# A change to a kernel

A Trainium2 kernel in Tile. Each change is traced through the code before it is run; then its result is given, and at the end why.

## The inputs

From the reference program:

~~~python
D_MODEL = 1024
BATCH = 1
SEQ = 256
DEPTH = 2
GRID_W = 64
CTX_LEN = 256
HEAD_DIM = 64
N_MIXERS = 4
GROUP_W = D_MODEL // N_MIXERS
HEADS = GROUP_W // HEAD_DIM
KV_HEADS_A = HEADS // 2
KV_HEADS_D = HEADS // 2
DIFF_DIM = HEAD_DIM // 2
WINDOW = 128
BLOCK_Q = 128
NA_ROWS = 8
NA_COLS = 16
ROPE_BASE = 10000.0
N_EXPERTS = 16
N_EXPERT_GROUPS = 4
EXPERTS_PER_GROUP = N_EXPERTS // N_EXPERT_GROUPS
TOP_K = 2
D_EXPERT = D_MODEL // 2
MOE_BLOCK = 256
ADA_CHUNKS = 6
EPS = 1e-6
NEG = -1e30
F32 = jnp.float32
COL_SIZES = (HEADS * HEAD_DIM, KV_HEADS_A * HEAD_DIM, KV_HEADS_A * HEAD_DIM,
             HEADS * HEAD_DIM, HEADS * HEAD_DIM, HEADS * HEAD_DIM,
             HEADS * 2 * DIFF_DIM, HEADS * 2 * DIFF_DIM, HEADS * HEAD_DIM,
             HEADS * HEAD_DIM, KV_HEADS_D * HEAD_DIM, KV_HEADS_D * HEAD_DIM)
D_IN = sum(COL_SIZES)
kernel_name = "hybrid_headgroup_diffusion_moe_trunk"
_drawn_inputs = setup_inputs
def setup_inputs(seed: int = 0) -> dict:
    key = jax.random.key(seed)
    ks = jax.random.split(key, 23)
    D = D_MODEL
    def nrm(k, shape, s):
        return jax.random.normal(k, shape, jnp.float32) * s
    def gain(k, shape):
        return 1.0 + 0.02 * jax.random.normal(k, shape, jnp.float32)
    return {
        "x": nrm(ks[0], (BATCH, SEQ, D), 1.0),
        "c": nrm(ks[1], (BATCH, D), 1.0),
        "ctx": nrm(ks[2], (BATCH, CTX_LEN, D), 1.0),
        "c_ctx": nrm(ks[3], (D,), 1.0),
        "ada_w": nrm(ks[4], (DEPTH, D, ADA_CHUNKS * D), 0.25 * D ** -0.5),
        "ada_b": nrm(ks[5], (DEPTH, ADA_CHUNKS * D), 0.02),
        "norm_mix_g": gain(ks[6], (DEPTH, D)),
        "norm_ffn_g": gain(ks[7], (DEPTH, D)),
        "w_in": nrm(ks[8], (DEPTH, D, D_IN), D ** -0.5),
        "qk_g_win": gain(ks[9], (DEPTH, 2, HEAD_DIM)),
        "qk_g_na": gain(ks[10], (DEPTH, 2, HEAD_DIM)),
        "qk_g_diff": gain(ks[11], (DEPTH, 2, DIFF_DIM)),
        "qk_g_gqa": gain(ks[12], (DEPTH, 2, HEAD_DIM)),
        "sink_win": nrm(ks[13], (DEPTH, HEADS), 0.5),
        "rpb_na": nrm(ks[14], (DEPTH, HEADS, 2 * NA_ROWS - 1, 2 * NA_COLS - 1), 0.1),
        "lambda_diff": nrm(ks[15], (DEPTH, 4, DIFF_DIM), 0.1),
        "out_gain": gain(ks[16], (DEPTH, D)),
        "w_out": nrm(ks[17], (DEPTH, D, D), D ** -0.5),
        "router_w": nrm(ks[18], (D, N_EXPERTS), D ** -0.5),
        "router_b": nrm(ks[19], (N_EXPERTS,), 0.01),
        "w_gate": nrm(ks[20], (DEPTH, N_EXPERTS, D, D_EXPERT), D ** -0.5),
        "w_up": nrm(ks[21], (DEPTH, N_EXPERTS, D, D_EXPERT), D ** -0.5),
        "w_down": nrm(ks[22], (DEPTH, N_EXPERTS, D_EXPERT, D), D_EXPERT ** -0.5),
    }
def setup_inputs(seed=0):
    import zlib
    import numpy as np
    out = dict(_drawn_inputs(seed))
    spreads = {}
    factors = {'norm_mix_g': 5.553,
     'norm_ffn_g': 3.436,
     'qk_g_win': 8.0,
     'qk_g_na': 8.0,
     'qk_g_diff': 8.0,
     'qk_g_gqa': 8.0,
     'sink_win': 8.0,
     'rpb_na': 6.792,
     'lambda_diff': 4.655,
     'out_gain': 8.0}
    for name, (base, spread) in spreads.items():
        noise = np.random.default_rng([zlib.crc32(name.encode()), seed]).standard_normal(out[name].shape)
        drawn = base * np.exp(spread * noise) if base else spread * noise
        out[name] = __import__('jax').numpy.asarray(drawn.astype(out[name].dtype))
    for name, factor in factors.items():
        out[name] = (out[name] * factor).astype(out[name].dtype)
    return out
~~~

## The kernel

This version passes the check below. Parts that the changes do not touch are left out, as marked.

~~~python
import math
from contextlib import ExitStack, nullcontext
import numpy as np
import concourse.bass as bass
import concourse.tile as tile
from concourse import mybir
from concourse.ap import dram_disjoint_views
from concourse.masks import make_identity
F32 = mybir.dt.float32
F32R = mybir.dt.float32r
F16 = mybir.dt.float16
BF16 = mybir.dt.bfloat16
# ... lines 13 to 16 left out
D = 1024
L = 2
# ... lines 19 to 21 left out
NE = 16
# ... lines 23 to 36 left out
GROUPS = ("C", "B", "A", "D")
CHUNKS = dict(A=("Aq", "Akv"), B=("Bq", "Bk", "Bv"), C=("Cq", "Ck", "Cv"), D=("Dq", "Dkv"))
ADAN = (0, 3, 5, 5, 4, 4, 5, 5, 4, 5)
CH = dict(Aq=0, Akv=256, Bq=512, Bk=768, Bv=1024, Cq=1280, Ck=1536, Cv=1792, Dq=2048, Dkv=2304)
YC = dict(A=0, B=2, C=4, D=6)
def body(tc, a, dbg=None):
    nc = tc.nc
    ctx = ExitStack()
    V, S, G, PE = nc.vector, nc.scalar, nc.gpsimd, nc.tensor
    def pool(name, bufs=1, space=None, stack=None, side=None):
        kw = {} if space is None else dict(space=space)
        if side is not None:
# ... lines 49 to 75 left out
    def add_ring(pl, tag, order):
        rings[tag] = pl
        for i in range(len(order)):
            pl.tile([128, 2048], F32, name=f"w{tag}{i}", bufs=1)
        slots_free.extend((tag, i) for i in order)
# ... lines 81 to 90 left out
    def stream(out, in_):
        with tc.issue_after(state["dma"]) if state["dma"] is not None else nullcontext():
# ... lines 93 to 106 left out
    def next_w(nm):
        if not issued:
            pump()
        n, tag, t = issued.pop(0)
        assert n == nm, (n, nm)
        used.append(tag)
        return t
    def done_w(n=1):
        for _ in range(n):
            slots_free.append(used.pop(0))
        pump()
    ada_q = []
    def jobs_ada(n):
        for _ in range(n):
            l, cg, k = ada_q.pop(0)
            jobs.append((f"ada{l}{cg}", 2048, a["ada_w"][l, 128 * k:128 * k + 128, 2048 * cg:2048 * cg + 2048]))
    for l in range(L):
# ... lines 124 to 127 left out
    order = [nm for g in GROUPS for nm in CHUNKS[g]]
    def job_in(l, nm):
        jobs.append((f"in{l}{nm}", 256, a["w_in"][l, :, CH[nm]:CH[nm] + 256]))
    for l in range(L):
        if l == 0:
            job_in(0, order[0])
# ... lines 134 to 137 left out
        for i, nm in enumerate(order):
# ... lines 139 to 145 left out
        for e in range(NE + 1):
            for hk in range(2):
                for nm in ("w_gate", "w_up"):
                    if e < NE:
# ... lines 150 to 171 left out
    X = {}
    def load_X(p, src, ts, dma):
        xx = p.tile([128, len(ts), D], F32, name=f"x{ts[0]}")
        for i, t in enumerate(ts):
            X[t] = xx[:, i]
            dma(X[t], src[128 * t:128 * t + 128])
# ... lines 178 to 243 left out
    modT = [const.tile([128, 2, 32], F32, name=f"modT{l}") for l in range(L)]
    amd = dram.tile([32, 512], F32, name="amd")
    acur = {}
    def ada_step(scr):
# ... lines 248 to 255 left out
        w = next_w(f"ada{l}{cg}")
# ... lines 257 to 259 left out
        done_w()
# ... lines 261 to 274 left out
    def ada_block(j, scr):
        pa = psum(("ada", "o")[j % 2])
        with tc.high_priority(200):
            for h in range(2):
                w = next_w(f"blk{j}")
# ... lines 280 to 282 left out
                done_w()
# ... lines 284 to 318 left out
    def lambdas(l):
# ... lines 320 to 323 left out
        V.tensor_reduce(lamt[:, 0:2], t, axis=AX.X, op=OP.add)
# ... lines 325 to 328 left out
    def stat(t, scr):
        ss = small.tile([128, 2], F32, name="ss")
        junk = scr.tile([128, 512], F32, name="z", bufs=2).bitcast(BF16)
        S.activation(junk, X[t], AF.Square, accum_out=ss[:, 0:1])
        rsqrt(ss[:, 1:2], ss[:, 0:1], D)
        return ss[:, 1:2]
    def make_hT(l, hTh, hTl, scr, ready):
        gs = small.tile([128, 2, 8], F32, name="gs", bufs=1)
        for s in range(2):
            xns = []
            for t in (2 * s, 2 * s + 1):
                ready(t)
                r = stat(t, scr)
                xn = scr.tile([128, D], F32, name="xn", bufs=4)
                V.tensor_scalar(xn, X[t], r, None, op0=OP.mult)
# ... lines 344 to 369 left out
    def split_w(nm, pl, tag, bufs):
        w = next_w(nm)
# ... lines 372 to 379 left out
        done_w()
        return wp
    def products(acc, hT, wp, t, ks, first=True, last=True):
        hh, hl = hT
# ... lines 384 to 388 left out
    def begin(hT, scr, ws):
        hTh, hTl = hT
        gs = small.tile([128, 2, 8], F32, name="gs", bufs=1)
        xns = []
        def norm(t):
            r = stat(t, scr)
            xn = scr.tile([128, D], F32, name="xn", bufs=4)
            V.tensor_scalar(xn, X[t], r, None, op0=OP.mult)
            xns.append(xn)
        nm = order[0]
        wp = split_w(f"in0{nm}", ws, "ws", 5)
        pp = [psum("mm") for _ in range(2)]
        accs = [pp[t // 2][:, 256 * (t % 2):256 * (t % 2) + 256] for t in range(4)]
        for kp in range(4):
# ... lines 403 to 423 left out
            for t in range(4):
                products(accs[t], hT, wp, t, range(2 * kp, 2 * kp + 2), t % 2 == 0, t % 2 == 1)
# ... lines 426 to 428 left out
    class Mixer:
# ... lines 430 to 434 left out
        def project(self, nm, tiles, done):
            l = self.l
            begun = self.begun.pop(nm, None)
            if begun is None:
                with prefer(l, -70, 0):
                    wp = split_w(f"in{l}{nm}", self.ws, "ws", 5)
            n = ADAN[order.index(nm)] if l == 0 else 0
            for i, t in enumerate(tiles):
                if begun is None:
                    acc = psum_x("mm", l, 3)[:, 0:256]
                    products(acc, self.hT, wp, t, range(8))
# ... lines 446 to 449 left out
                if later is not None:
                    self.pending.append(later)
                for _ in range(n * (i + 1) // len(tiles) - n * i // len(tiles)):
# ... lines 453 to 456 left out
        def heads(self, nm, g, nh, d, rope, isq, v=None):
# ... lines 458 to 464 left out
            dst = [self.st.tile([128, 4, nq], F32R, name=tag, bufs=self.nst[tag]) for _ in range(units // 4)]
            def done(t, acc):
# ... lines 467 to 471 left out
                V.tensor_reduce(ss[:, :nh], sq.rearrange("p (h d) -> p h d", d=d), axis=AX.X, op=OP.add)
                if v is not None:
# ... lines 474 to 548 left out
        def soft(self, s, t, k0, key, h, z, scale=-1.0):
# ... lines 550 to 561 left out
            V.tensor_reduce(nm[:, 0:1], s[:, k0:512], axis=AX.X, op=OP.min)
# ... lines 563 to 576 left out
        def attend(self, key, st):
# ... lines 578 to 586 left out
            for j in range(2):
                PTs = [self.sm.tile([128, 4, 256], F32, name="PT", bufs=self.nPT) for _ in range(2)]
# ... lines 589 to 652 left out
        def out_pass(self, keys, w, ts, gate, scr, eng):
            for t in ts:
                for h in range(2):
# ... lines 656 to 662 left out
                    x = X[t][:, 512 * h:512 * h + 512]
                    eng.tensor_add(x, x, z)
                yield t
    h2d = [dram.tile([512 - 256 * l, D], F32, name=f"h2d{l}") for l in range(L)]
    yd = [dram.tile([1024 - 512 * l, D], F32, name=f"yd{l}") for l in range(L)]
    x1d = dram.tile([256, D], F32, name="x1d")
    class Moe:
        order = staticmethod(pinned)
        def __init__(self, l, tiles, pers, scr):
            self.l, self.tiles, self.scr = l, tiles, scr
            nt = self.nt = len(tiles)
            CAP = self.CAP = CAPS[l]
            self.tiles_m = 4 if CAP > 64 else 2
            self.posm = pers.tile([128, nt, NE], F32, name="posm")
# ... lines 677 to 699 left out
        def persistent(self, pers):
            nt, CAP = self.nt, self.CAP
            self.wts = pers.tile([128, nt, 2], F32, name="wts")
            self.idx_g = pers.tile([CAP, NE], I32, name="idxg")
            self.idx64 = pers.tile([128, NE], I32, name="idx64")
            self.idx32 = pers.tile([128, NE], I32, name="idx32") if CAP > 64 else None
            self.idv = pers.tile([128, nt, NE, 2], F16, name="idv")
            self.isl = pers.tile([128, 2, 2, NE], F32, name="isl")
            self.ydv = dram_disjoint_views(yd[self.l][:, :], 2 * NE)
            self.gb, self.sb = {}, {}
            l, scr = self.l, self.scr
            nfg = scr.tile([128, D], F32, name="h2", bufs=3)
            nc.scalar.dma_start(nfg, bass.AP(tensor=a["norm_ffn_g"].tensor, offset=a["norm_ffn_g"].offset + l * D,
                                             ap=[[0, 128], [1, D]]))
            for s in range(2):
                gb = self.gb[s] = scr.tile([128, D], F32, name=f"gb{s}")
                sb = self.sb[s] = scr.tile([128, D], F32, name=f"sb{s}")
# ... lines 717 to 719 left out
        def keep(self, i, t, r, ex):
            h2 = self.scr.tile([128, D], F32, name="h2", bufs=3)
            nc.scalar.activation(h2, X[t], AF.Copy, scale=r)
# ... lines 723 to 725 left out
        def token_tile(self, t):
# ... lines 727 to 730 left out
            for hk in range(2):
                pt = psum("tr").rearrange("p (q n) -> p q n", n=128)
                for k in range(4):
                    PE.transpose(pt[:, k], X[t][:, 512 * hk + 128 * k:512 * hk + 128 * k + 128], ident)
# ... lines 735 to 747 left out
        def route(self):
# ... lines 749 to 756 left out
            def rank(src, g, nm):
# ... lines 758 to 762 left out
                V.tensor_reduce(rk, d, axis=AX.X, op=OP.add)
# ... lines 764 to 768 left out
            V.tensor_reduce(gsc, sel4, axis=AX.X, op=OP.add)
# ... lines 770 to 778 left out
            if self.late is not None:
# ... lines 780 to 788 left out
        def tables(self, oh, M, pp):
# ... lines 790 to 797 left out
            def rest():
                V.tensor_mul(wv, oh, score.unsqueeze(1).to_broadcast([128, 2, nt, 16]))
                V.tensor_reduce(w2, wv, axis=AX.X, op=OP.add)
                V.tensor_add(wsum, w2[:, 0], w2[:, 1])
                V.reciprocal(wsum, wsum)
                V.tensor_mul(self.wts.rearrange("p t k -> p k t"), w2, wsum.unsqueeze(1).to_broadcast([128, 2, nt]))
                V.tensor_reduce(self.mx[:, 0:1], pp[:, n16:n16 + 16], axis=AX.X, op=OP.max)
                V.tensor_copy(self.mxi, self.mx[0:1, 0:1])
            self.rest = rest
        def slot_batch(self, e0, n, bank="o"):
# ... lines 808 to 816 left out
            def spread():
                pr = psum("S")
                self.order(PE.matmul(pr[:, 0:n], lhsT=C["rep64"][:CAP], rhs=dd[:CAP, :n], start=True, stop=True))
                V.tensor_scalar(self.idx64[:, c4], pr[:, 0:n], 2.0, C["half"][:, 0:1], op0=OP.mult, op1=OP.add)
                if CAP > 64:
                    self.order(PE.matmul(pr[:, 8:8 + n], lhsT=C["rep32"][:CAP], rhs=dd[:CAP, :n], start=True, stop=True))
# ... lines 823 to 827 left out
        def start(self):
            spread = self.slot_batch(0, 2)
            self.gsl = []
            for i in range(2):
                gt = t4k.tile([128, D], F32, name="t4k", bufs=4)
# ... lines 833 to 835 left out
            spread()
            self.slot_batch(2, 2, "S")()
        def slots(self, n, pos_ap, idv_ap, p_i, scr):
            nt = self.nt
            for i in range(nt):
                o_ = scr.tile([128, 128], F16, name="ohs", bufs=16)
                V.tensor_scalar(o_[:, :n], iot1[:, :n], pos_ap(i), None, op0=OP.is_equal)
                self.order(PE.matmul(p_i, lhsT=o_[:, :n], rhs=idv_ap(i), start=i == 0, stop=i == nt - 1))
        def gather(self, gt, ix):
            G.indirect_dma_start(out=gt, out_offset=None, in_=h2d[self.l][:, :],
                                 in_offset=bass.IndirectOffsetOnAxis(ap=ix, axis=0),
                                 bounds_check=128 * self.nt - 1, oob_is_err=False)
        def scatter(self, ix, y, parts, view=None):
            yo = yd[self.l] if view is None else self.ydv[view]
            G.indirect_dma_start(out=yo.rearrange("r (h n) -> (r h) n", h=parts),
                                 out_offset=bass.IndirectOffsetOnAxis(ap=ix, axis=0),
                                 in_=y, in_offset=None, bounds_check=256 * self.nt * parts - 1, oob_is_err=False)
        def to_xT(self, gt, n):
            xT = self.p2.tile([128, 8, 128], F32, name="xT", bufs=2)[:, :, :n]
            for hk in range(2):
                pt = psum("tr").rearrange("p (q n) -> p q n", n=128)
                for k in range(4):
                    self.order(PE.transpose(pt[:, k, :n], gt[:n, 512 * hk + 128 * k:512 * hk + 128 * k + 128], ident[:n, :n]))
                evac(xT[:, 4 * hk:4 * hk + 4], pt[:, :, :n], every=2)
            return xT
        def tokens(self, e):
            xT = self.to_xT(self.gsl[e % 2], self.CAP)
            if e + 2 < NE:
                self.gather(self.gsl[e % 2][:self.CAP], self.idx_g[:, e + 2:e + 3])
            return xT
        def first(self, e, between=None):
            l, CAP = self.l, self.CAP
            xT = self.xt.pop(e)
            pa = psum("mm")
            pb = psum(("ada", "o")[e % 2]) if CAP > 64 else None
            for hk in range(2):
                w = [next_w(f"e{l}"), next_w(f"e{l}")]
                for k in range(4):
                    for c in range(self.tiles_m):
                        m = 128 // self.tiles_m
                        t = c % (64 // m)
                        self.order(PE.matmul(pa[m * c:m * c + m], lhsT=xT[:, 4 * hk + k, m * t:m * t + m],
                                             rhs=w[m * c // 64][:, k], start=hk == 0 and k == 0, stop=hk == 1 and k == 3))
                if CAP > 64:
                    for k in range(4):
                        for c in range(4):
                            self.order(PE.matmul(pb[32 * c:32 * c + 32, 0:256], lhsT=xT[:, 4 * hk + k, 64:96],
                                                 rhs=w[c // 2][:, k, 256 * (c % 2):256 * (c % 2) + 256],
                                                 start=hk == 0 and k == 0, stop=hk == 1 and k == 3))
                done_w(2)
                if hk == 0 and between is not None:
                    between()
            return pa, pb
        def tk(self):
            t = t4k.tile([128, D], F32, name="t4k", bufs=4)
            self.sg2 = t[64:128, 0:256]
            return t[0:64, 0:512], t[0:64, 512:1024]
        def wide(self):
            t = t4k.tile([128, D], F32, name="t4k", bufs=4)
            return t[:, 0:512], t[:, 512:1024]
        def hidden(self, pa, pb):
            p2 = self.p2
            sg, h = self.tk()
            S.activation(sg, pa[0:64], AF.Silu)
            V.tensor_mul(h, sg, pa[64:128])
            pt = psum("tr").rearrange("p (q n) -> p q n", n=64)
            n = 4
            for k in range(4):
                self.order(PE.transpose(pt[:, k], h[:, 128 * k:128 * k + 128], ident[0:64, 0:64]))
            if pb is not None:
                h2 = p2.tile([64, 256], F32, name="hh2", bufs=2)
                S.activation(self.sg2, pb[0:64, 0:256], AF.Silu)
                V.tensor_mul(h2, self.sg2, pb[64:128, 0:256])
                for k in range(2):
                    self.order(PE.transpose(pt[:, 4 + k], h2[:, 128 * k:128 * k + 128], ident[0:64, 0:64]))
                n = 6
            hT = p2.tile([128, 8 if self.CAP > 64 else 4, 64], F32, name="hT", bufs=2 if self.CAP > 64 else 1)
            S.activation(hT[:, :n], pt[:, :n], AF.Copy)
            self.hT = hT
        def second(self, e):
# ... lines 916 to 923 stand in the diff
                        m = 128 // self.tiles_m
# ... lines 925 to 938 stand in the diff
            for i, h in ((0, slice(0, 512)), (1, slice(512, 768)))[:2 if self.CAP > 64 else 1]:
                S.activation(g[:, h], self.g5[1][:, h], AF.Copy, scale=self.isl[:, i, 1, e:e + 1])
                V.scalar_tensor_tensor(g[:, h], self.g5[0][:, h], self.isl[:, i, 0, e:e + 1], g[:, h],
                                       op0=OP.mult, op1=OP.add)
            return g
        def store(self, e, py, py2):
            p2 = self.p2
            g = self.gates(e)
            y = p2.tile([128, 512], F32, name="y", bufs=2)
            V.tensor_mul(y, py, g[:, 0:512])
            self.scatter(self.idx64[:, e:e + 1], y, 2, 2 * e)
            if py2 is not None:
                y2 = p2.tile([128, 256], F32, name="y2", bufs=2)
                V.tensor_mul(y2, py2[:, 0:256], g[:, 512:768])
                self.scatter(self.idx32[:, e:e + 1], y2, 4, 2 * e + 1)
        def experts(self, p2):
            self.p2, self.xt = p2, {}
            self.start()
            self.fetch(0)
# ... lines 958 to 963 stand in the diff
            return self.slot_batch(e + 4, 4, "S") if e % 4 == 0 and e + 4 < NE else None
        def fetch(self, e):
            if e < NE:
                self.xt[e] = self.tokens(e)
        def next(self, e, p):
            def between():
                self.hidden(*p)
                spread = self.later_slots(e)
                self.fetch(e + 2)
                if spread is not None:
                    spread()
                self.rows_back()
            if e + 1 < NE:
                return self.first(e + 1, between)
            self.hidden(*p)
        def rows_back(self):
            pass
        def overflow(self):
            l, nt, CAP, p2 = self.l, self.nt, self.CAP, self.p2
            state["dma"] = None
            v = nc.values_load(self.mxi[:1, :1], min_val=0, max_val=512)
            with tc.If(v > CAP):
                ecol = p2.tile([128, 1], F32, name="ecol")
                V.memset(ecol, 0.0)
                with tc.For_i(0, NE, 1) as ei:
                    eq = p2.tile([128, 16], F32, name="eq")
                    V.tensor_scalar(eq, iot[:, 0:16], ecol, None, op0=OP.is_equal)
                    V.tensor_scalar(ecol, ecol, 1.0, None, op0=OP.add)
                    pe_ = p2.tile([128, nt, 16], F32, name="pe_")
                    eqb = eq.unsqueeze(1).to_broadcast([128, nt, 16])
                    V.tensor_mul(pe_, self.posm, eqb)
                    pos = p2.tile([128, nt], F32, name="pos")
                    V.tensor_reduce(pos, pe_, axis=AX.X, op=OP.add)
                    idc = p2.tile([128, nt, 2], F16, name="idc")
                    for k in range(2):
                        V.tensor_mul(pe_, self.idv[:, :, :, k], eqb)
                        idf = p2.tile([128, nt], F32, name="idf")
                        V.tensor_reduce(idf, pe_, axis=AX.X, op=OP.add)
                        V.tensor_copy(idc[:, :, k], idf)
                    for b in range(-(-(128 * nt - CAP) // 128)):
                        posb = p2.tile([128, nt], F32, name="posb")
                        V.tensor_scalar(posb, pos, -float(CAP + 128 * b), None, op0=OP.add)
                        pi = psum("o")
                        self.slots(128, lambda i: posb[:, i:i + 1], lambda i: idc[:, i], pi[:, 0:2], p2)
                        ix = p2.tile([128, 2], I32, name="ix")
                        V.tensor_add(ix, pi[:, 0:2], C["offs"])
                        self.gather(self.gsl[0], ix[:, 0:1])
                        y = self.general(ei, self.to_xT(self.gsl[0], 128))
                        for c in range(2):
                            h = slice(512 * c, 512 * c + 512)
                            z = p2.tile([128, 512], F32, name="y", bufs=2)
                            for s, op in enumerate((OP.is_lt, OP.is_ge)):
                                ms = p2.tile([128, 1], F32, name="ms")
                                V.tensor_scalar(ms, ix[:, 1:2], 512.0, None, op0=op)
                                g = p2.tile([128, 512], F32, name="wk", bufs=2)
                                r = mod_row(l, s, 5) + c
                                nc.sync.dma_start(g, amd[r:r + 1].to_broadcast([128, 512]))
                                if s:
                                    V.scalar_tensor_tensor(z, g, ms, z, op0=OP.mult, op1=OP.add)
                                else:
                                    V.tensor_scalar(z, g, ms, None, op0=OP.mult)
                            V.tensor_mul(y[:, h], y[:, h], z)
                        self.scatter(ix[:, 1:2], y, 1)
        def general(self, ei, xT):
            l, p2 = self.l, self.p2
            pgs = []
            for nm in ("w_gate", "w_up"):
                pg = psum("mm")
                for k in range(8):
                    wk = p2.tile([128, 1, 512], F32, name="wk", bufs=2)
                    nc.sync.dma_start(wk, a[nm][l, bass.ds(ei, 1), 128 * k:128 * k + 128].rearrange("e p n -> p e n"))
                    PE.matmul(pg, lhsT=xT[:, k], rhs=wk[:, 0], start=k == 0, stop=k == 7)
                pgs.append(pg)
            sg, h = self.wide()
            S.activation(sg, pgs[0], AF.Silu)
            V.tensor_mul(h, sg, pgs[1])
            pt = psum("tr").rearrange("p (q n) -> p q n", n=128)
            for k in range(4):
                PE.transpose(pt[:, k], h[:, 128 * k:128 * k + 128], ident)
            hT = p2.tile([128, 4, 128], F32, name="hT", bufs=2)
            S.activation(hT, pt, AF.Copy)
            y = p2.tile([128, D], F32, name="yo")
            for hf in range(2):
                py = psum("S")
                for f in range(4):
                    wk = p2.tile([128, 1, 512], F32, name="wk", bufs=2)
                    nc.sync.dma_start(wk, a["w_down"][l, bass.ds(ei, 1), 128 * f:128 * f + 128,
                                                      512 * hf:512 * hf + 512].rearrange("e p n -> p e n"))
                    PE.matmul(py, lhsT=hT[:, f], rhs=wk[:, 0], start=f == 0, stop=f == 3)
# ... lines 1053 to 1065 stand in the diff
            self.tw = self.twp[:, :, 0:3 * NE].rearrange("p t (e x) -> p t e x", x=3)
            self.wsum = pers.tile([128, self.nt], F32, name="wsum")
            self.h2s = {}
        def keep(self, i, t, r, ex):
            hi, lo = self.h2s[i] = [t4k.tile([128, D], F32R, name="t4k", bufs=4) for _ in range(2)]
            def late():
                V.scalar_tensor_tensor(lo, X[t], r, hi.bitcast(F32), op0=OP.mult, op1=OP.subtract)
            with tc.issue_after(ex):
                S.activation(hi, X[t], AF.Copy, scale=r)
            self.late = late
            if i < self.nt - 1:
                late()
        def modulated(self, xT, px, d):
            sc, sh = self.gs[:, 0, d:d + 1], modT[self.l][:, 0, 16 + d:17 + d]
            if d % 2:
                V.tensor_scalar(xT, px, sc, sh, op0=OP.mult, op1=OP.add)
            else:
                S.activation(xT, px, AF.Identity, bias=sh, scale=sc)
        def tables(self, oh, M, pp):
            nt, scr, tw = self.nt, self.scr, self.tw
            n16 = 16 * nt
            wsum = self.wsum
            for t in range(nt):
                G.tensor_scalar(tw[:, t, :, 0], iot[:, 0:16], 0.0, C["tok"][:, t:t + 1], op0=OP.mult, op1=OP.add)
            G.tensor_copy(self.twp[:, :, 3 * NE:], tw[:, :, 0, 0:1])
            ms = scr2[:, 0, 0:nt, 0:NE]
            V.tensor_mul(ms, M, self.score)
            V.tensor_reduce(self.mx[:, 0:1], pp[:, n16:n16 + 16], axis=AX.X, op=OP.max)
            def rest():
                V.tensor_reduce(wsum, ms, axis=AX.X, op=OP.add)
                V.reciprocal(wsum, wsum)
                V.tensor_mul(ms, ms, wsum.unsqueeze(2).to_broadcast([128, nt, 16]))
                V.tensor_copy(tw[:, :, :, 1], ms)
                V.tensor_sub(tw[:, :, :, 2], ms, tw[:, :, :, 1].bitcast(F32))
                V.tensor_copy(self.mxi, self.mx[0:1, 0:1])
            self.rest = rest
        def onehot(self, e0):
            p2, nt, n = self.p2, self.nt, 4
            self.OH = []
            for t in range(nt):
                o = p2.tile([128, n, 2, 64], F32R, name=f"OH{t}")
                V.tensor_tensor(o, iot1[:, 0:64].unsqueeze(1).unsqueeze(1).to_broadcast([128, n, 2, 64]),
                                self.posm[:, t, e0:e0 + n].unsqueeze(2).unsqueeze(3).to_broadcast([128, n, 2, 64]),
                                op=OP.is_equal)
                self.OH.append(o)
        def batch(self, e0):
            p2, nt, n, OH = self.p2, self.nt, 4, self.OH
            xT = p2.tile([128, 8, 64 * n], F32, name="xTb")
            for dp in range(4):
                px = psum(("tr", "mm")[dp % 2]).rearrange("p (d n) -> p d n", d=2)
                for j in range(2):
                    d = 2 * dp + j
                    for i in range(2 * nt):
                        self.order(PE.matmul(px[:, j].rearrange("p (e x) -> p e x", x=64),
                                             lhsT=self.h2s[i % nt][i // nt][:, 128 * d:128 * d + 128],
                                             rhs=OH[i % nt][:, :, 0], start=i == 0, stop=i == 2 * nt - 1))
                for j in range(2):
                    self.modulated(xT[:, 2 * dp + j], px[:, j], 2 * dp + j)
            for e in range(n):
                self.xt[e0 + e] = xT[:, :, 64 * e:64 * e + 64]
        def weights(self, e0):
            p2, nt, n, OH = self.p2, self.nt, 4, self.OH
            pw = psum("S")
            for e in range(n):
                for t in range(nt):
                    self.order(PE.matmul(pw[:, 8 * e:8 * e + 4], lhsT=OH[t][:, e].rearrange("p c x -> p (c x)"),
                                         rhs=self.twp[:, t, 3 * (e0 + e):3 * (e0 + e) + 4], start=t == 0, stop=t == nt - 1))
            sw = p2.tile([128, n, 3], F32, name="sw", bufs=2)
            pv = pw[:, 0:8 * n].rearrange("p (e x) -> p e x", x=8)
            V.tensor_copy(sw[:, :, 0:1], pv[:, :, 0:1])
            V.tensor_reduce(sw[:, :, 1:2], pv[:, :, 1:3], axis=AX.X, op=OP.add)
            V.tensor_scalar(sw[:, :, 2:3], sw[:, :, 0:1], -128.0, None, op0=OP.add)
            for e in range(n):
                self.sw[e0 + e] = sw[:, e]
        def fetch(self, e):
            pass
        def later_slots(self, e):
            pass
        def tk(self):
            return self.sgh[64:128], self.sgh[0:64]
        def wide(self):
            t = self.p2.tile([128, D], F32, name="sgh")
            return t[:, 0:512], t[:, 512:1024]
        def store(self, e, py, py2):
# ... lines 1150 to 1161 left out
            def add():
                for t in range(nt):
                    for c in range(2):
                        self.order(PE.matmul(self.acc[t, c], lhsT=oT[:, t], rhs=ys[:, c], start=False, stop=e == NE - 1))
# ... lines 1166 to 1169 left out
        def experts(self, p2):
# ... lines 1171 to 1178 left out
            for (t, c), acc in self.acc.items():
                self.order(PE.matmul(acc, lhsT=ident, rhs=X[t][:, 512 * c:512 * c + 512], start=True, stop=False))
            self.rest()
            self.weights(0)
            add_tile("x", xx.rearrange("p t n -> p (t n)"))
            for e in range(NE):
                more = e % 4 == 2 and e + 2 < NE
# ... lines 1186 to 1193 left out
        def finish(self, p2):
            self.p2 = p2
            x = slot([y for y in slots_free if y[0] == "a"][0])
            for t in range(self.nt):
                X[t] = x[:, D * t:D * t + D]
                for c in range(2):
                    h = slice(512 * c, 512 * c + 512)
                    if c:
                        V.tensor_copy(X[t][:, h], self.acc[t, c])
                    else:
                        S.activation(X[t][:, h], self.acc[t, c], AF.Copy)
            self.overflow()
            for t in range(self.nt):
                (nc.sync, nc.scalar)[t].dma_start(a["out"][128 * t:128 * t + 128], X[t])
        def overflow(self):
# ... lines 1209 to 1211 left out
            with tc.If(v > CAP):
                ecol = p2.tile([128, 1], F32, name="ecol")
                V.memset(ecol, 0.0)
                with tc.For_i(0, NE, 1) as ei:
# ... lines 1216 to 1222 left out
                    V.tensor_reduce(pos[:, :, 0], pe_, axis=AX.X, op=OP.add)
                    V.tensor_add(pe_, self.tw[:, :, :, 1].bitcast(F32), self.tw[:, :, :, 2].bitcast(F32))
                    V.tensor_mul(pe_, pe_, eqb)
                    V.tensor_reduce(pos[:, :, 1], pe_, axis=AX.X, op=OP.add)
                    for b in range(-(-(128 * nt - CAP) // 128)):
# ... lines 1228 to 1242 left out
                        for t in range(nt):
# ... lines 1244 to 1248 left out
                            for c in range(2):
# ... lines 1250 to 1257 left out
                                V.tensor_add(X[t][:, h], X[t][:, h], z)
# ... lines 1259 to 1262 left out
    for l in range(L):
        need_ctx = l < L - 1
        tiles = list(range(4)) if need_ctx else [0, 1]
# ... lines 1266 to 1269 left out
        hp = pool(f"hT{l}", stack=stP, side=P)
        hT = [hp.tile([128, 8, 512], F32R, name=f"hT{i}") for i in range(2)]
        ws = pool(f"ws{l}", stack=stP, side=P)
        stg = pool(f"stg{l}", stack=stP, side=P)
        with ExitStack() as st4:
            hs = pool(f"hs{l}", stack=st4, side=P)
            begun = {}
            if l == 0:
                load_X(hs, a["xc"], range(4), nc.scalar.dma_start)
                begun = begin(hT, hs, ws)
            else:
                make_hT(l, *hT, hs, lambda t: moe.combine(t, fin))
        if l == 0:
            C.update(late_consts())
        else:
            stM.close()
            stX.close()
            add_ring(pool("ringd", side=Q), "d", range(ND))
        lam_init = lambdas(l)
        tables(l, GROUPS[0])
        m = Mixer(l, need_ctx, lam_init)
        m.hT, m.ada, m.begun = hT, ap_, begun
        m.ws, m.stg = ws, stg
        m.st = pool(f"st{l}", stack=stQ, side=Q)
        m.sm = pool(f"sm{l}", stack=stQ, side=Q)
        m.nst = dict(st=5) if need_ctx else dict(st=3, stq=3)
        m.nPT = 3 if need_ctx else 2
        for g, g1 in zip(GROUPS, GROUPS[1:]):
            m.chunks(g)
            with tc.issue_after(state["pow"]):
                tables(l, g1)
            for st in range(2 if need_ctx else 1):
                m.attend(g, st)
        g = GROUPS[-1]
        m.chunks(g)
        stP.close()
        dma = stream if NC[l] else nc.scalar.dma_start
        stX = ExitStack()
        xx = load_X(pool(f"X{l}", stack=stX, side=P), a["xc"] if l == 0 else x1d, tiles, dma)
        pers = pool(f"pers{l}", stack=stX, side=P)
        ring_c = pool(f"ringc{l}", stack=stX, side=P)
        stR = ExitStack()
        scr = pool(f"op{l}", stack=stR, side=P)
        gate = {}
        for s in range(len(tiles) // 2):
            gate[s] = scr.tile([128, D], F32, name=f"gate{s}") if need_ctx else t4k.tile([128, D], F32, name="t4k", bufs=4)
            bcast(gate[s], l, s, 2, dma)
        add_ring(ring_c, "c", range(NC[l]))
        moe = (Moe if l < L - 1 else MoeOnChip)(l, tiles, pers, scr)
        for st in range(2 if need_ctx else 1):
            m.attend(g, st)
        stQ.close()
        stB = ExitStack()
        add_ring(pool(f"ringb{l}", stack=stB, side=Q), "b", NB[l])
        w = {k: next_w(f"out{l}{k}") for k in GROUPS[:-1]}
        for _ in m.out_pass(GROUPS[:-1], w, tiles, gate, scr, G):
            pass
        done_w(3)
        w = {g: next_w(f"out{l}{g}")}
        for t in m.out_pass((g,), w, tiles, gate, scr, V):
            moe.token_tile(t)
        done_w()
        moe.route()
        if l < L - 1:
            moe.rest()
        stR.close()
        if l == L - 1:
            add_tile("t", tab)
        stM = ExitStack()
        p2 = pool(f"moe{l}", stack=stM, side=P)
        if l < L - 1:
            moe.g5 = {}
            for s in range(len(tiles) // 2):
                g = moe.g5[s] = p2.tile([128, 768], F32, name=f"g5{s}")
                r = mod_row(l, s, 5)
                for c in range(4):
                    if c < 2:
                        nc.sync.dma_start(g[64 * c:64 * c + 64, 0:512], amd[r + c:r + c + 1].to_broadcast([64, 512]))
                    nc.sync.dma_start(g[32 * c:32 * c + 32, 512:768],
                                        amd[r + c // 2:r + c // 2 + 1, 256 * (c % 2):256 * (c % 2) + 256].to_broadcast([32, 256]))
        else:
            moe.gate = p2.tile([128, 512], F32, name="gh")
            for c in range(2):
                r = mod_row(l, 0, 5) + c
# ... lines 1354 to 1361 stand in the diff
        if l == L - 1:
            moe.finish(pool("ov", side=Q))
        if l < L - 1:
            fin = pool(f"fin{l}", stack=stM, side=P)
    stM.close()
    stX.close()
    ctx.close()
def _rope_tables():
    p = np.arange(256)
    row, col = (p // 64).astype(np.float32), (p % 64).astype(np.float32)
    def table(h):
        half = h // 2
        inv = (np.float32(10000.0) ** (-np.arange(half, dtype=np.float32) / np.float32(half))).astype(np.float32)
        cs, sn = [], []
        for pos in (row, col):
            ang = (pos[:, None] * inv).astype(np.float32).astype(np.float64)
            c, s = np.cos(ang), np.sin(ang)
            cs += [c, c]
            sn += [-s, s]
        return np.concatenate(cs + sn, axis=1).astype(np.float32)
    t64, t32 = table(32), table(16)
    return np.concatenate([t64, t32], axis=1)
def _constants():
    cn = np.zeros((128, CNN), np.float32)
    r = _rope_tables()
    cn[:, 0:192], cn[:, 192:384] = r[:128], r[128:]
    qc = np.arange(128) % 64
    cs = np.clip(qc - 8, 0, 48)
    kc = np.arange(64)
    ok = (kc[None] >= cs[:, None]) & (kc[None] < cs[:, None] + 16)
    cn[:, 384:448] = np.where(ok, 0.0, 1e30)
    return cn
def _layout(i):
    g = {k: np.asarray(v) for k, v in i.items()}
    o = {}
    o["xc"] = np.concatenate([g["x"][0], g["ctx"][0]], axis=0)
    pk = np.zeros((128, PKN), np.float32)
    def put(nm, v):
        pk[:, PK[nm][0]:PK[nm][0] + v.shape[1]] = v
    put("c", np.stack([g["c"][0], g["c_ctx"]], 1).reshape(8, 128, 2).transpose(1, 0, 2).reshape(128, 16))
    for nm, src in (("nmg", "norm_mix_g"), ("nfg", "norm_ffn_g")):
        put(nm, g[src].reshape(2, 8, 128).transpose(2, 0, 1).reshape(128, 16))
    perm = _perm()
    put("og", g["out_gain"][:, perm].reshape(2, 8, 128).transpose(2, 0, 1).reshape(128, 16))
    put("ab", g["ada_b"][0, :2048].reshape(16, 128).T)
    put("rw", g["router_w"].reshape(8, 128, 16).transpose(1, 0, 2).reshape(128, 128))
    o["pk"] = pk
    rows = np.zeros((RWN,), np.float32)
    for l in range(2):
        rows[448 * l:448 * l + 448] = np.concatenate([
            g["qk_g_win"][l].ravel(), g["qk_g_gqa"][l].ravel(), g["qk_g_diff"][l].ravel(), g["qk_g_na"][l].ravel()])
    rows[896:904] = g["sink_win"].ravel()
    rows[904:920] = g["router_b"]
    rows[920:1176] = g["lambda_diff"].ravel()
    o["rows"] = rows
    o["cn"] = _constants()
    p = np.arange(128)
    qc = p % 64
    kc = np.arange(64)
    dc = np.clip(kc[None] - qc[:, None] + 15, 0, 30)
    t = np.zeros((2, 128, 2, 4, 4, 64), np.float32)
    rpb = g["rpb_na"]
    for i in range(2):
        for half in range(2):
            qr = 2 * i + half
            pp = slice(64 * half, 64 * half + 64)
            for kr in range(4):
                t[:, pp, i, :, kr, :] = rpb[:, :, kr - qr + 7, :][:, :, dc[pp]].transpose(0, 2, 1, 3)
    o["rpbt"] = t.reshape(2, 128, 2, 4, 256)
    o["w_out"] = np.ascontiguousarray(g["w_out"][:, perm])
    for nm in ("ada_w", "ada_b", "w_in", "w_gate", "w_up", "w_down", "norm_ffn_g"):
        o[nm] = g[nm]
    return {k: np.ascontiguousarray(v) for k, v in o.items()}
def _perm():
    idx = []
    for c in range(8):
        base = (c // 2) * 256
        j = c % 2
        for p in range(128):
            hh, d = p // 64, p % 64
# ... lines 1442 to 1445 left out
def kernel(**inputs):
# ... lines 1447 to 1456 left out
    args["out"] = nc.dram_tensor("out_0_dram", (SEQ, D), F32, kind="ExternalOutput").ap()
# ... lines 1458 to 1460 left out
    return r.results[0]["out_0_dram"].reshape(1, SEQ, D)
~~~

## The check

Each version is built for the chip and then run in the instruction-level simulator with its race detector on. The run must end, and the outputs must be finite and agree with the reference within bounds. A version can fail by a data race, a semaphore race, a deadlock, NaN or inf, wrong values, a read of memory that it has not written, or a refusal by the build. The simulator fills memory that was never written with NaN and refuses most reads of bytes that still belong to an earlier tile. Tile gives a tile its slot at its first write; tiles of one tag take their slots in the order in which the code first writes them, while other ready work may be reordered; a deadlock over slots is found when the kernel is built. The race detector takes semaphore waits and drains, with what follows from them, as order. Queue order serves between TensorE's matmuls and transposes, except in the row-tile case below; on another engine it does not order a compute instruction's write after an earlier compute instruction's read, whatever the distance. It also counts as data races, when nothing orders them, two engines on one PSUM bank and 32-partition quadrant, reads included; two matmuls from different row tiles of one tiling mode into one bank and quadrant; and two Pool instructions in which different Q7 cores both read or both write the same 16 partitions, the cores being counted from each operand's start partition. A wait on an engine's compute instruction covers its earlier compute instructions. Most reads of SBUF or PSUM bytes last written under another tensor's name are refused, padding included.

## Change 1, to the kernel above

~~~diff
--- before.py
+++ after.py
@@ -916,8 +916,7 @@
             l, hT = self.l, self.hT
             py = psum("S")
             py2 = psum("S") if self.CAP > 64 else None
-            for hf in range(2):
-                wd = next_w(f"e{l}")
+            def main(hf, wd):
                 for g in range(2):
                     f = 2 * hf + g
                     for c in range(self.tiles_m):
@@ -925,14 +924,26 @@
                         t, h = c % (64 // m), 512 * (m * c // 64)
                         self.order(PE.matmul(py[m * c:m * c + m], lhsT=hT[:, f, m * t:m * t + m], rhs=wd[:, g, h:h + 512],
                                              start=f == 0, stop=f == 3))
-                if py2 is not None:
-                    for g in range(2):
-                        f = 2 * hf + g
-                        for c in range(4):
-                            self.order(PE.matmul(py2[32 * c:32 * c + 32, 0:256],
-                                                 lhsT=hT[:, 4 + f % 2, 32 * (f // 2):32 * (f // 2) + 32],
-                                                 rhs=wd[:, g, 256 * c:256 * c + 256], start=f == 0, stop=f == 3))
-                done_w()
+            def rest(hf, wd):
+                for g in range(2):
+                    f = 2 * hf + g
+                    for c in range(4):
+                        self.order(PE.matmul(py2[32 * c:32 * c + 32, 0:256],
+                                             lhsT=hT[:, 4 + f % 2, 32 * (f // 2):32 * (f // 2) + 32],
+                                             rhs=wd[:, g, 256 * c:256 * c + 256], start=f == 0, stop=f == 3))
+            if py2 is not None and e == NE - 1:
+                wd = [next_w(f"e{l}") for _ in range(2)]
+                for part in (main, rest):
+                    for hf in range(2):
+                        part(hf, wd[hf])
+                done_w(2)
+            else:
+                for hf in range(2):
+                    wd = next_w(f"e{l}")
+                    main(hf, wd)
+                    if py2 is not None:
+                        rest(hf, wd)
+                    done_w()
             self.store(e, py, py2)
         def gates(self, e):
             g = self.p2.tile([128, 768], F32, name="gsel", bufs=2)
@@ -958,6 +969,8 @@
             p = self.first(0, lambda: self.fetch(1))
             for e in range(NE):
                 q = self.next(e, p)
+                if e == NE - 1:
+                    self.overflow()
                 self.second(e)
                 p = q
         def later_slots(self, e):
@@ -1053,13 +1066,13 @@
                 V.tensor_copy(y[:, 512 * hf:512 * hf + 512], py)
             return y
         def combine(self, t, scr):
-            yy = scr.tile([128, 2, D], F32, name="yy", bufs=3)
+            yy = scr.tile([128, 2, D], F32, name="yy", bufs=4)
             for k in range(2):
                 stream(yy[:, k], yd[self.l][256 * t + k:256 * t + 256:2])
             for k in range(2):
                 V.scalar_tensor_tensor(X[t], yy[:, k], self.wts[:, t, k:k + 1], X[t], op0=OP.mult, op1=OP.add)
             if t < 2:
-                nc.sync.dma_start(x1d[128 * t:128 * t + 128], X[t])
+                nc.scalar.dma_start(x1d[128 * t:128 * t + 128], X[t])
     class MoeOnChip(Moe):
         def persistent(self, pers):
             self.twp = pers.tile([128, self.nt, 3 * NE + 1], F32R, name="tw")
@@ -1354,8 +1367,6 @@
                 nc.scalar.dma_start(moe.gate[64 * c:64 * c + 64], amd[r:r + 1].to_broadcast([64, 512]))
         with ExitStack() as stE:
             moe.experts(pool(f"moee{l}", stack=stE, side=P))
-            if l < L - 1:
-                moe.overflow()
         drop_ring("c")
         drop_ring("b")
         stB.close()
~~~

### Trace

1. Hunks in the diff's order.
   - `second`: the matmul loops become closures `main` (into `py`) and `rest` (into `py2`). For `e == NE - 1` with `py2`, two weight tiles are taken, then main 0, main 1, rest 0, rest 1, then `done_w(2)`.
   - `experts`: `self.overflow()` now runs between `next(15)` and `second(15)`.
   - `combine`: tag `yy` goes from 3 to 4 buffers, and the `x1d` store moves from the sync queue to the scalar queue.
   - Bottom: the `moe.overflow()` after `experts` goes.

2. `second`, middle trip e=7. The else branch takes one tile, runs `main(0, wd)`, `rest(0, wd)`, `done_w()`, then the same for hf=1. That is the old sequence matmul for matmul. Where `CAP <= 64`, `py2` is None, so the else branch never calls `rest`. No difference there.

3. `second`, e=15, with `py2` present. `tiles_m` is 4, so m=32, and c=0..3 writes partitions 32c..32c+31 of `py`. f runs 0,1 (hf=0) and 2,3 (hf=1); `start` falls on f=0 and `stop` on f=3. Does the regrouping break an accumulation group? By the Trainium skill on PSUM, `first_mm` clears the bits of one bank times the quadrants written. The four c writes at f=0 touch four different quadrants of `py`. `py2` is a second `psum("S")` tile, and two live tiles do not share a bank. Its group sees f=0,1,2,3 in order as well. The K rows span the full 128 partitions of `hT` and `wd`, so there is a single row tile. The sums are the same.

4. Weight tiles at e=15. Can two `next_w` calls before a `done_w` starve? `first` already does `w = [next_w(...), next_w(...)]` followed by `done_w(2)` on this ring, and each `done_w` pumps. `second(14)` has returned everything it took, so nothing is held when the two are taken. Names: both jobs are consumed as `e{l}` in hf order, and `wd[0]`, `wd[1]` go to hf 0 and 1. `done_w(2)` pops `used` in the same order, so `slots_free` receives the same sequence.

5. The moved overflow: which values live across it? `next(15)` runs only `self.hidden(*p)`, leaving `self.hT` for `second(15)`. Inside the If, `general` assigns a local `hT` and not `self.hT`, so the Python name survives. It does allocate tag `hT` from the same `p2`, with `bufs=2` when CAP > 64. Sizes: [128, 8, 64] and [128, 4, 128] are both 2048 bytes per partition.

6. Slots of tag `hT`. hT(14) is last read in `second(14)`, before the If. hT(15) holds one slot until `second(15)`, after the If. With nt=4 and CAP between 65 and 128, the b loop runs `-(-(512-CAP)//128)`, which is 4 trips for CAP=96, each allocating one `hT`. Does the second allocation need the slot of hT(15), which would be a cycle through the If? Slots come from a free pool. Trip b=0 takes the slot of hT(14) and releases it after its `py` matmuls; trip b=1 finds that slot free again. Only one in-loop `hT` needs to live at a time, since `general` finishes with its own before the next. No wait on hT(15) arises; one slot is enough.

7. The other tags in the If. `t4k` (4): `gsl[0]` holds one; the `tk` tile of e=15 is read only by `hidden(15)`; `wide` takes one per trip. `xT` (2): `xt[15]` was popped by `first(15)` and read there, so both are free. `y` (2): store(14)'s tile is read by a scatter that precedes the If; store(15) takes its tile after it. `gsel` is untouched. PSUM: `first(15)`'s `pa` and `pb` are read in `hidden(15)`, and `py`, `py2` of e=15 get their banks at first write, after the If. `general`'s `mm`, `tr`, `S` and `slots`' `o` therefore meet no live bank of this class.

8. `self.gsl[0]` in the overflow. `tokens(14)` read it, and its refill is skipped because 16 is not below NE. `to_xT` for e=14 ran in the fetch long before. Gathering into it is a tracked write after read.

9. Results in `yd`. Overflow writes the base `yd[self.l]`; `store(15)` afterwards writes views 30 and 31. Before, views were written first and the base last. Could base rows clobber, or race with, rows of expert 15? In-capacity positions and positions above CAP name different assignments, hence different rows, in either order. If v <= CAP the block does not run at all. `combine` reads `yd` after both. The helper behind `dram_disjoint_views` is not printed; with disjoint rows a missing edge would not change a value.

10. `state["dma"] = None` now comes before the last `done_w(2)`. `stream` uses `nullcontext()` for None, so a following pump issues without an edge into the If, and later ones chain on an instruction outside it. `slots` and `to_xT` call `self.order` inside the block, and `second(15)` calls it after. The body of `pinned` is left out. Layer 1's matmuls, also pinned, followed the block before this change, so an outward edge is not necessarily new.

11. Layer 1. The bottom hunk guarded overflow with `l < L - 1`. `MoeOnChip` has its own `experts` and calls `self.overflow()` in `finish`. The new call sits in `Moe.experts`, so layer 0 alone runs it. It runs once, with `stE` still open, so `p2` has the same tags as before and no growth.

12. `combine`. `yy` is [128, 2, 1024] fp32, 8 KiB; four buffers make 32 KiB in `fin0`, up 8 KiB. `fin0` opens after `stE` has closed and freed `moee0`. The layer 1 pools (`hT1` at 32 KiB, `ws1`, `stg1`, `hs1`) are open at the same time, but ring and side sizes are left out, so the total cannot be formed. The lines show no overrun. Each t fills both k halves before they are read.

13. `x1d` store on `nc.scalar`. The Activation queue issues HWDGE DMAs by the Trainium skill's DMA page, SBUF to DRAM is legal, and no cast or transpose is asked for. `load_X(..., x1d, ...)` later reads it. Queue order would not make that safe, but the tracked dependency waits on the completion semaphore.

14. Weighing. Nothing printed gives a certain fault. The residual risks are the 8 KiB on side P and edges leaving the If through `pinned`. The riskiest new access is the read of hT(15) after a block that uses its tag; it is closed by `bufs=2 if self.CAP > 64`, with one slot serving the loop. The forecast is that it passes.

Verdict before the run: it passes the check (chance of passing: 76 in 100).

### Result

The version deadlocked.

~~~text
DeadlockException: Deadlock detected!
Tile wa0_8038 (needed by I-8039, InstDMACopy from kernel.py::93) is waiting for a slot of tag 'wa0' (without tag= or offset=, a tile's tag is its name) of pool 'ring' (bufs=1); all of that tag's slots are held by wa0_7101.
Tile hT_7499 (needed by I-7377, BassTileConditionalBlock from kernel.py::998) is waiting for a slot of tag 'hT' (without tag= or offset=, a tile's tag is its name) of pool 'moee0' (bufs=2); only 1 of that tag's slots is held (by hT_7361), but this control-flow block can't start until as many are free as its body uses.
If the tiles on a line above must be live at the same time, raise bufs= for their tag or give some of them another tag.
  line 1469, in kernel: with _tile.TileContext(nc) as tc:
~~~

## Trying a fix

The second line names the fault: the If block I-7377 asks for hT_7499, tag `hT` of `moee0`, bufs=2. Only hT_7361 holds a slot, but, as the message puts it, this block can't start until as many of tag `hT`'s slots are free as its body uses. hT_7361 is the tile that `hidden(15)` leaves in `self.hT`; its last readers are the matmuls of `second(15)`. The added call of `self.overflow()` puts the block before them, and `self.order` likely pins them behind it. The copy waiting for wa0_7101 is a consequence: likely a weight tile those matmuls still hold. Trace step 6 counted slots trip by trip. One cure is to give the tile in `general` a tag with no tile live across the block. Tag `wk` is body-only, also 2048 bytes per partition with two buffers; bufs=3 could merely enlarge the body's demand.

~~~diff
--- before.py
+++ after.py
@@ -1054,5 +1054,5 @@
             for k in range(4):
                 PE.transpose(pt[:, k], h[:, 128 * k:128 * k + 128], ident)
-            hT = p2.tile([128, 4, 128], F32, name="hT", bufs=2)
+            hT = p2.tile([128, 4, 128], F32, name="hTo", tag="wk", bufs=2)
             S.activation(hT, pt, AF.Copy)
             y = p2.tile([128, D], F32, name="yo")
~~~

The block no longer asks for tag `hT`, so hT(15) can wait for `second(15)`. Inside `general`, the gate and up tiles of `wk` are released before the transposes; `hTo` then holds one slot while the down weights pass through the other. No pool grows. Of the body's printed tags, only `gsl` in `t4k` stays live across the block, as before. Left are the pinned edges leaving the If and the fourth `yy` buffer, which outweigh the rest. Chance of passing: 77 in 100.

The patched version passed the check.

The run confirms that moving the block's tile off tag `hT` ends the deadlock; the patched version was not run on a chip. The patch cures the fault for the check and keeps the moved call. In `general`, while `hTo` holds one of two `wk` slots, the down weights have one. The pinning of `self.order` and the weight tile's identity were guesses at left-out lines, and that `wk` is body-only was read from the printed lines alone; the run does not show whether `v > CAP` held.

## Why change 1 failed

The deciding rule is the message's own: a control-flow block "can't start until as many are free as its body uses". The body's whole demand on a tag is therefore met before its first instruction, however briefly each tile would live. Before the change the same demand was harmless: overflow was called after `experts`, when no `hT` tile had a reader left, so both slots could come free.

On a chip. The build stops while the instructions are being ordered, so no program exists and nothing reaches a chip.

The trace in hindsight. Step 6 failed. It asked the right question and closed it with "Only one in-loop `hT` needs to live at a time" and "one slot is enough". That assumes the block takes slots one by one as its instructions run, whereas its need has to be free before it starts.

The step had already counted four trips, and knew that hT(15) is held until `second(15)`. The count of slots that the whole body uses was the one missing.

Step 7 rests on the same trip-by-trip reasoning where it says `wide` "takes one per trip". Its result for the other tags is borne out only in so far as the message names no other tag of this block and the patched version passes. Step 14 then cites `bufs=2 if self.CAP > 64` as the closing line, although those two slots are the ones that the block and hT(15) could not share. The waiting `wa0` load does not count against step 4: the patch left the weight ring alone, and that wait went too.

To carry over. When a change moves a control-flow block between the write and the last read of a tile, count, for each tag of which the body uses no tile that is already live, the slots (at most `bufs`) that the block's whole body uses for its own tiles, and require that many to be able to come free before it starts; that one slot could serve trip after trip does not show that the body uses only one. A tile that is live across the block does not by itself stop it: `gsl[0]` holds a slot of `t4k`, from which `wide` also takes tiles in the body, and the patched version passes.
